# A change to a kernel

A Trainium2 kernel in Tile for eight cores. Each change is traced through the code before it is run; then its result is given, and at the end why.

## The inputs

From the reference program:

~~~python
D_MODEL = 1024
BATCH = 1
SEQ = 512
DEPTH = 1
DEC_BATCH = 1
DEC_SEQ = 1024
PAST_LEN = 128
GRID_W = 64
HEAD_DIM = 64
A_HEADS = 8
A_KV_HEADS = 2
A_GROUP = A_HEADS // A_KV_HEADS
B_HEADS = 8
NA_ROWS_MAX = 8
NA_COLS = 16
Q_BLOCK = 128
D_FF = 4 * D_MODEL
ROPE_THETA = 10000.0
ALPHA = (2 * DEPTH) ** 0.25
BETA = (8 * DEPTH) ** -0.25
EPS = 1e-6
A_Q = A_HEADS * HEAD_DIM
A_KV = A_KV_HEADS * HEAD_DIM
B_W = B_HEADS * HEAD_DIM
N_IN = A_Q + 2 * A_KV + 3 * B_W + 2 * D_MODEL
SPLIT_POINTS = [A_Q, A_Q + A_KV, A_Q + 2 * A_KV, A_Q + 2 * A_KV + B_W,
                A_Q + 2 * A_KV + 2 * B_W, A_Q + 2 * A_KV + 3 * B_W,
                A_Q + 2 * A_KV + 3 * B_W + D_MODEL]
RPB_R = 2 * NA_ROWS_MAX - 1
RPB_C = 2 * NA_COLS - 1
kernel_name = "hybrid_gqa_natten_deepnorm_encoder"
_drawn_inputs = setup_float32
def setup_float32(seed: int = 0) -> dict:
    key = jax.random.key(0)
    ks = jax.random.split(key, 20)
    f32 = jnp.float32
    nrm = lambda k, shape, s: jax.random.normal(k, shape, f32) * s
    return {
        "x_prompt": nrm(ks[0], (BATCH, SEQ, D_MODEL), 1.0),
        "x_sample": nrm(ks[1], (DEC_BATCH, DEC_SEQ, D_MODEL), 1.0),
        "c_prompt": nrm(ks[2], (BATCH, D_MODEL), 1.0),
        "c_sample": nrm(ks[3], (DEC_BATCH, D_MODEL), 1.0),
        "w_ada": nrm(ks[4], (DEPTH, D_MODEL, 6 * D_MODEL), 0.5 * D_MODEL ** -0.5),
        "b_ada": nrm(ks[5], (DEPTH, 6 * D_MODEL), 0.02),
        "w_in": nrm(ks[6], (DEPTH, D_MODEL, N_IN), D_MODEL ** -0.5),
        "q_norm_a": 1.0 + nrm(ks[7], (DEPTH, HEAD_DIM), 0.05),
        "k_norm_a": 1.0 + nrm(ks[8], (DEPTH, HEAD_DIM), 0.05),
        "rpb_b": nrm(ks[9], (DEPTH, B_HEADS, RPB_R, RPB_C), 0.1),
        "w_out_a": nrm(ks[10], (DEPTH, A_Q, D_MODEL), A_Q ** -0.5),
        "w_out_b": nrm(ks[11], (DEPTH, B_W, D_MODEL), B_W ** -0.5),
        "w_out": nrm(ks[12], (DEPTH, D_MODEL, D_MODEL), BETA * D_MODEL ** -0.5),
        "ln_mix_g": 1.0 + nrm(ks[13], (DEPTH, D_MODEL), 0.05),
        "ln_mix_b": nrm(ks[14], (DEPTH, D_MODEL), 0.02),
        "w_ff1": nrm(ks[15], (DEPTH, D_MODEL, D_FF), D_MODEL ** -0.5),
        "w_ff2": nrm(ks[16], (DEPTH, D_FF, D_MODEL), BETA * D_FF ** -0.5),
        "ln_ff_g": 1.0 + nrm(ks[17], (DEPTH, D_MODEL), 0.05),
        "ln_ff_b": nrm(ks[18], (DEPTH, D_MODEL), 0.02),
    }
def setup_float32(seed=0):
    import zlib
    import numpy as np
    out = dict(_drawn_inputs(seed))
    spreads = {}
    factors = {'q_norm_a': 8.0, 'k_norm_a': 8.0, 'rpb_b': 8.0, 'ln_mix_b': 2.807, 'ln_ff_b': 2.909}
    for name, (base, spread) in spreads.items():
        noise = np.random.default_rng([zlib.crc32(name.encode()), seed]).standard_normal(out[name].shape)
        drawn = base * np.exp(spread * noise) if base else spread * noise
        out[name] = __import__('jax').numpy.asarray(drawn.astype(out[name].dtype))
    for name, factor in factors.items():
        out[name] = (out[name] * factor).astype(out[name].dtype)
    return out
def setup_inputs():
    return {k: jnp.asarray(v).astype(jnp.bfloat16) for k, v in setup_float32(0).items()}
~~~

## The kernel

This version passes the check below. Parts that the changes do not touch are left out, as marked.

~~~python
import numpy as np
import ml_dtypes
from concourse import mybir
import concourse.bass as bass
A = mybir.AluOpType
AF = mybir.ActivationFunctionType
AX = mybir.AxisListType.X
BF = mybir.dt.bfloat16
FH = mybir.dt.float16
F32 = mybir.dt.float32
W8 = ("core_a", "core_b", "hbm")
EPS = 1e-6
ALPHA = 2.0 ** 0.25
NEG = -1e30
def input_shard_spec():
    return {
        "x_sample": (None, W8, None),
        "x_prompt": (None, W8, None),
        "w_ada": (None, W8, None),
        "c_prompt": (None, W8),
        "c_sample": (None, W8),
        "rpb_b": (None, W8, None, None),
    }
# ... lines 24 to 41 left out
def _rope():
    out = np.zeros((8, 128, 2, 192), np.float16)
    inv = 1.0 / (10000.0 ** (np.arange(16) * 2.0 / 32))
    for r in range(8):
        t = np.concatenate([np.arange(128) + 128 * r, np.arange(64) + 64 * r])
        ang = np.concatenate([(t // 64)[:, None] * inv[None], (t % 64)[:, None] * inv[None]], -1)
        for d in range(64):
            co, si = np.cos(ang[:, d // 2]), np.sin(ang[:, d // 2])
            for h in (0, 64):
                out[r, d + h, 0] = co
                out[r, d + h, 1] = si if d % 2 == 0 else -si
    return out
def kernel(tc, ins, outs):
    nc = tc.nc
    G = [list(range(8))]
# ... lines 57 to 59 left out
    V, S, P, T = nc.vector, nc.scalar, nc.gpsimd, nc.tensor
    with tc.sbuf_pool(name="sb", bufs=1) as sb, tc.psum_pool(name="pp", bufs=1) as pp, \
            tc.manual_schedule(engines={mybir.EngineType.SP}):
        def st(shape, dt, name, tag=None, bufs=1):
            return sb.tile(shape, dt, name=name, tag=tag or name, bufs=bufs)
        cnt = [0]
        PB = {"S": 3, "ST": 2, "mm": 1, "O": 2}
        def ps(tag):
            cnt[0] += 1
            return pp.tile([128, 512], F32, name=f"ps{cnt[0]}", tag=tag, bufs=PB[tag])
        def mm(out, l, r, start=True, stop=True):
            return T.matmul(out, l, r, start=start, stop=stop, skip_group_check=True)
        rr = [0]
        def evac(out, in_, scale=None, eng=None):
            rr[0] += 1
            e = eng or ("act" if rr[0] % 2 else "dve")
            if e == "act":
                S.activation(out, in_, AF.Copy, scale=1.0 if scale is None else scale)
            elif scale is None:
                V.tensor_copy(out, in_)
            else:
                V.tensor_scalar(out=out, in0=in_, scalar1=float(scale), scalar2=None, op0=A.mult)
        eps = st([128, 1], F32, "eps")
        V.memset(eps[:], EPS)
        S.preload_act_table_set("natural_log_exp_and_others")
        wada1 = st([128, 4096], BF, "wada1", tag="w", bufs=12)
        wada2 = st([128, 4096], BF, "wada2", tag="w", bufs=12)
        cc_ = st([128, 2], BF, "cc_")
        xs = st([128, 1024], BF, "xs")
        xp = st([64, 1024], BF, "xp")
        cst = st([128, 832], BF, "cst")
        rope = st([128, 2, 192], FH, "rope")
# ... lines 92 to 95 left out
        nc.scalar.dma_start(out=cc_[:, 1:2], in_=ins["c_prompt"][0].rearrange("(p o) -> p o", o=1))
        nc.sync.dma_start(out=xs[:], in_=ins["x_sample"][0])
        nc.scalar.dma_start(out=cst[:, 0:128], in_=cst_d[:, 0:128])
        nc.scalar.dma_start(out=wada1[:, 0:2048], in_=ins["w_ada"][0][:, 0:2048])
        nc.sync.dma_start(out=xp[:], in_=ins["x_prompt"][0])
        nc.sync.dma_start(out=rows[0:48], in_=ins["b_ada"][0].rearrange("(a b) -> a b", b=128))
        nc.scalar.dma_start(out=cst[:, 128:832], in_=cst_d[:, 128:832])
        nc.gpsimd.dma_start(out=rpb[0:15], in_=ins["rpb_b"][0, 0])
        nc.gpsimd.dma_start(out=rope[:], in_=rope_d[bass.ds(pid, 1)].rearrange("o p a b -> (o p) a b"))
        for i, nm in enumerate(["q_norm_a", "k_norm_a"]):
            nc.gpsimd.dma_start(out=rows[48 + i:49 + i].rearrange("p (j d) -> p j d", j=2),
                              in_=ins[nm][0:1].unsqueeze(1).to_broadcast([1, 2, 64]))
        ident = cst[:, 0:128]
        ones_d = cst[:, 384:512]
        NB = 12
        wch = {}
        pieces = []
        def wload(key, view, width=4096):
            t = sb.tile([128, 4096], BF, name=f"w_{key}", tag="w", bufs=NB)
# ... lines 115 to 118 left out
            for a, b in ((0, hk), (hk, k)):
                i = nc.sync.dma_start(out=tv[:, a:b], in_=view[:, a:b])
                if len(pieces) >= 2:
                    tc.add_manual_dep(i.ins, pieces[-2].ins.name,
                                      mybir.DependencyInfo(mybir.DependencyClass.Sync, mybir.DependencyReason.DATA),
                                      reason="")
                pieces.append(i)
            wch[key] = tv
        win_v = ins["w_in"][0].rearrange("(k p) n -> p k n", p=128)
        def load_win(j):
            wload(f"in{j}", win_v[:, :, 512 * j:min(4352, 512 * j + 512)])
# ... lines 130 to 137 left out
        XU = st([128, 2, 8, 192], BF, "XU")
        xT, uT = XU[:, 0], XU[:, 1]
        xa = st([128, 8, 192], BF, "xa")
        pcol = st([128, 50], F32, "pcol")
        gcol = st([128, 32], BF, "gcol")
        gcolf = st([128, 32], F32, "gcolf")
        BB = st([128, 960], BF, "BB")
        BU = st([128, 512], BF, "BU")
        raw = st([64, 15, 64], BF, "raw", tag="nb", bufs=2)
        rq = st([128, 2, 192], FH, "rq")
        rk = st([128, 2, 192], FH, "rk")
# ... lines 149 to 153 left out
        ms1 = st([128, 32], F32, "ms1")
        md1 = st([128, 8, 32], F32, "md1")
        mod1 = st([128, 16, 2], F32, "mod1")
        rp4 = st([128, 64], BF, "rp4")
        P.memset(rp4[:], 0.0)
        def tr8(src, n, tag="S"):
            t = ps(tag)
            tb = t[:].bitcast(BF)
            for k in range(8):
                T.transpose(tb[:, n * k:n * k + n], src[0:n, 128 * k:128 * k + 128], ident[0:n, 0:n])
            return tb[:, 0:8 * n].rearrange("p (k n) -> p k n", k=8)
        wz = st([128, 512], BF, "wz", tag="npT", bufs=3)
        V.memset(wz[:], 0.0)
        def warm(n):
            t = ps("mm")
            for i in range(n):
                mm(t[:], wz[:, 0:128], wz[:])
        def startup():
            S.activation(ce[:], cc_[:], AF.Exp, scale=-1.0)
            V.tensor_scalar(out=ce[:], in0=ce[:], scalar1=1.0, scalar2=None, op0=A.add)
            V.reciprocal(out=cf[:], in_=ce[:])
            V.tensor_tensor(out=cs[:], in0=cc_[:], in1=cf[:], op=A.mult)
            warm(10)
            m1 = ps("mm")
            for i in range(16):
                mm(m1[:, 2 * i:2 * i + 2], wada1[:, 128 * i:128 * i + 128], cs[:])
            bs = st([128, 2, 6], F32, "bs")
            mv = st([128, 2], F32, "mv")
            rs_ = st([128, 1], F32, "rs_")
            xhs = st([128, 1024], BF, "xhs")
            xhp = st([64, 1024], BF, "xhp")
            pst = st([64, 4], F32, "pst")
            for j in range(2):
                V.bn_stats(out=bs[:, j], in_=xs[:, 512 * j:512 * j + 512])
            V.bn_aggr(out=mv[:], in_=bs[:].rearrange("p a b -> p (a b)"))
            c1 = V.tensor_copy(ms1[:], m1[:, 0:32])
            tc.add_manual_dep(in1b.ins, c1.ins.name,
                              mybir.DependencyInfo(mybir.DependencyClass.Sync, mybir.DependencyReason.DATA), reason="")
            with tc.collective(replica_groups=G, shared_outs=[md1[:]], sems=1) as cc:
                inc = cc.remote_dma_broadcast_einops(md1[:], ms1[:], remote_sem=cc.sems[0], repeat="R p f -> S p R f")
                cc.wait_inc(cc.sems[0], inc, acquire=[md1[:]])
            S.activation(rs_[:], mv[:, 1:2], AF.Ln, bias=eps[:])
            S.activation(rs_[:], rs_[:], AF.Exp, scale=-0.5)
            S.activation(xhp[:], xp[:], AF.Identity, accum_out=pst[:, 0:1])
            V.tensor_scalar(out=xhs[:], in0=xs[:], scalar1=mv[:, 0:1], scalar2=rs_[:], op0=A.subtract, op1=A.mult)
            V.tensor_scalar(out=pst[:, 0:1], in0=pst[:, 0:1], scalar1=-1.0 / 1024, scalar2=None, op0=A.mult)
            S.activation(xhp[:], xp[:], AF.Square, bias=pst[:, 0:1], accum_out=pst[:, 1:2])
            S.activation(pst[:, 2:3], pst[:, 1:2], AF.Ln, scale=1.0 / 1024, bias=eps[0:64])
            S.activation(pst[:, 2:3], pst[:, 2:3], AF.Exp, scale=-0.5)
            warm(2)
            h = tr8(xhs, 128)
            V.tensor_copy(xT[:, :, 0:128], h)
            pc = ps("O")
            pcb = pc[:].bitcast(BF)
            T.transpose(pcb[:, 0:50], rows[0:50], ident[0:50, 0:50])
            V.tensor_copy(pcol[:], pcb[:, 0:50])
            V.tensor_scalar(out=pcol[:, 8:24], in0=pcol[:, 8:24], scalar1=1.0, scalar2=None, op0=A.add)
            V.tensor_scalar(out=pcol[:, 32:48], in0=pcol[:, 32:48], scalar1=1.0, scalar2=None, op0=A.add)
            rx = tr8(xs, 128, "ST")
            V.tensor_scalar(out=xhp[:], in0=xp[:], scalar1=pst[:, 0:1], scalar2=pst[:, 2:3], op0=A.add, op1=A.mult)
            rxp = tr8(xp, 64, "ST")
            h = tr8(xhp, 64)
            V.tensor_copy(xT[:, :, 128:192], h)
            t = ps("O")
            T.transpose(t[:].bitcast(BF)[0:31, 0:15], rpb[0:15, 0:31], ident[0:15, 0:15])
            for i in range(4):
                V.tensor_copy(rp4[32 * i:32 * i + 31, 15 * i:15 * i + 15], t[:].bitcast(BF)[0:31, 0:15])
            bm = bias_mm()
            V.tensor_reduce(out=mod1[:], in_=md1[:].rearrange("p r (t c) -> p t c r", c=2), axis=AX, op=A.add)
            V.tensor_tensor(out=mod1[:], in0=mod1[:], in1=pcol[:, 0:16].unsqueeze(2).to_broadcast([128, 16, 2]), op=A.add)
            for k in range(8):
                V.tensor_scalar(out=uT[:, k, 0:128], in0=xT[:, k, 0:128], scalar1=mod1[:, 8 + k, 0:1],
                                scalar2=mod1[:, k, 0:1], op0=A.mult, op1=A.add)
                if k < 5:
                    S.activation(uT[:, k, 128:192], xT[:, k, 128:192], AF.Identity, scale=mod1[:, 8 + k, 1:2],
                                 bias=mod1[:, k, 1:2])
                else:
                    P.tensor_scalar(out=uT[:, k, 128:192], in0=xT[:, k, 128:192], scalar1=mod1[:, 8 + k, 1:2],
                                    scalar2=mod1[:, k, 1:2], op0=A.mult, op1=A.add)
            for hf in range(2):
                S.activation(raw[:, :, 32 * hf:32 * hf + 32], bm[hf][0:64, 0:480].rearrange("p (c r) -> p r c", r=15), AF.Copy)
            S.activation(xa[:, :, 0:128], rx, AF.Copy, scale=ALPHA)
            S.activation(xa[:, :, 128:192], rxp, AF.Copy, scale=ALPHA)
            V.tensor_scalar(out=rk[:], in0=rope[:], scalar1=pcol[:, 49:50], scalar2=None, op0=A.mult)
            V.tensor_scalar(out=rq[:], in0=rope[:], scalar1=pcol[:, 48:49], scalar2=0.125, op0=A.mult, op1=A.mult)
        def bias_mm():
            r_ = []
            for hf in range(2):
                t = ps("O")
                for c in range(8):
                    c0 = 32 * hf + 4 * c
                    mm(t[0:64, 60 * c:60 * c + 60], cst[:, 512 + 63 - c0:512 + 127 - c0], rp4[:, 0:60])
                r_.append(t)
            return r_
        def bias_tables():
            mk = cst[0:64, 640:704].unsqueeze(1)
            V.tensor_tensor(out=bbv[0:64], in0=raw[:], in1=mk.to_broadcast([64, 15, 64]), op=A.add)
            V.tensor_copy(bbv[64:128, 1:15], bbv[0:64, 0:14])
            V.tensor_copy(buv[0:64], bbv[0:64, 3:11])
            V.tensor_copy(buv[64:128], bbv[0:64, 3:11])
        def gparams():
            pc = ps("O")
            pcb = pc[:].bitcast(BF)
            T.transpose(pcb[:, 0:32], rows2[0:32], ident[0:32, 0:32])
            S.activation(gcol[:], pcb[:, 0:32], AF.Copy)
            S.activation(gcolf[:], pcb[:, 0:32], AF.Copy)
        P.memset(BB[64:128, 0:64], 0.0)
        SQK = st([128, 2, 8, 192], FH, "SQK")
        sQA, sKA = SQK[0:64, 0], SQK[0:64, 1]
        sQB = st([128, 8, 192], BF, "sQB")
        sKB = st([128, 8, 192], BF, "sKB")
        sV = st([128, 8, 192], BF, "sV")
        qa_s = st([128, 1024], FH, "qa_s")
        qa_p = st([128, 512], FH, "qa_p")
        ka_s = st([128, 1024], FH, "ka_s")
        ka_p = st([128, 512], FH, "ka_p")
        for t_, v_ in ((qa_s, 0.0), (qa_p, 0.0), (ka_s, 256.0), (ka_p, 256.0)):
            V.memset(t_[64:128], v_)
        qb_s = st([128, 1024], BF, "qb_s")
# ... lines 273 to 278 left out
        NM = st([128, 12, 65], FH, "NM")
        V.memset(NM[:], 0.0)
        mxs = st([128, 12, 2], F32, "mxs")
        oSA = st([128, 8, 64], BF, "oSA", tag="md1")
        oSB = st([128, 8, 64], BF, "oSB")
        oPA = st([64, 8, 64], BF, "oPA")
# ... lines 285 to 288 left out
        VT = st([128, 19, 129], BF, "VT")
# ... lines 290 to 293 left out
        def proj(i, tag=None, t=None, k0=0, k1=8):
            if t is None:
                pcy[0] += 1
                t = ps(tag or ("ST", "ST", "mm", "S")[pcy[0] % 4])
            ch = wch[f"in{i // 4}"]
            c = (i % 4) * 128
            for k in range(k0, k1):
                mm(t[:, 0:192], ch[:, k, c:c + 128], uT[:, k], start=(k == 0), stop=(k == 7))
            return t
        rst = {}
        def ropeA(i):
            t = proj(i)
            sq = st([128, 192], BF, f"sq{i}", tag="sq", bufs=2)
            S.activation(sq[:], t[:, 0:192], AF.Square)
            rst[i] = [t, sq]
        def ropeB(i):
            t, sq = rst[i]
            r = ps("O")
            mm(r[:, 0:192], cst[:, 256:384], sq[:])
            rl = st([128, 192], F32, f"rl{i}", tag="rl", bufs=2)
            S.activation(rl[:], r[:, 0:192], AF.Ln, bias=eps[:])
            S.activation(rl[:], rl[:], AF.Exp, scale=-0.5)
            qn = st([128, 192], FH, f"qn{i}", tag="qn", bufs=2)
            V.tensor_tensor(out=qn[:], in0=t[:, 0:192], in1=rl[:], op=A.mult)
            ab = st([128, 2, 192], FH, f"ab{i}", tag="ab", bufs=2)
            tab = rk if i == 4 else rq
            V.tensor_tensor(out=ab[:], in0=qn[:].unsqueeze(1).to_broadcast([128, 2, 192]), in1=tab[:], op=A.mult)
            rst[i] = ab
        def ropeC(i):
            ab = rst[i]
            o = [ps("S"), ps("S")]
            for m_, st_ in ((0, True), (1, False)):
                for h in range(2):
                    c_ = (128, 704)[h] + 64 * m_
                    mm(o[h][0:64, 0:192], cst[:, c_:c_ + 64], ab[:, m_], start=st_, stop=not st_)
            for h in range(2):
                if i == 4:
                    evac(sKA[:, 4 * h], o[h][0:64, 0:192], eng="act")
                    V.tensor_copy(sKA[:, 4 * h + 1:4 * h + 4], sKA[:, 4 * h].unsqueeze(1).to_broadcast([64, 3, 192]))
                else:
                    evac(sQA[:, 2 * i + h], o[h][0:64, 0:192], eng=("act", "dve")[h])
        def bproj(j):
            dst, b, scale = (sQB, 6, 0.125) if j < 4 else (sKB, 10, None)
            t = proj(b + j % 4)
            e = ("act", "dve")[j % 2]
            evac(dst[64:128, 2 * (j % 4)], t[0:64, 0:192], scale, eng=e)
            evac(dst[64:128, 2 * (j % 4) + 1], t[64:128, 0:192], scale, eng=e)
        def vproj(j):
            if j == 0:
                t = proj(5)
                for g_ in range(2):
                    evac(sV[0:64, 4 * g_], t[64 * g_:64 * g_ + 64, 0:192], eng="act")
                    V.tensor_copy(sV[0:64, 4 * g_ + 1:4 * g_ + 4], sV[0:64, 4 * g_].unsqueeze(1).to_broadcast([64, 3, 192]))
            else:
                t = proj(13 + j)
                for g_ in range(2):
                    evac(sV[64:128, 2 * (j - 1) + g_], t[64 * g_:64 * g_ + 64, 0:192], eng=("act", "dve")[j % 2])
        def a2a(pairs):
            outs_ = [d for d, _ in pairs]
            with tc.collective(replica_groups=G, shared_outs=outs_, sems=len(pairs)) as cc:
                incs = []
                for i, (d, s_) in enumerate(pairs):
                    incs.append(cc.remote_dma_broadcast_einops(d, s_, remote_sem=cc.sems[i], rearrange="R p S f -> S p R f"))
                for i, (d, s_) in enumerate(pairs):
                    cc.wait_inc(cc.sems[i], incs[i], acquire=[d])
        def r8(ap):
            return ap.rearrange("p (r f) -> p r f", r=8)
        KD = {"p": (qa_p, ka_p, qb_p, kb_p, 4, 8), "s": (qa_s, ka_s, qb_s, kb_s, 8, 0)}
        def gS(kind, t, j):
            q, k, _, _, nkt, b = KD[kind]
            ix = b + t
            s_ = ps("S")
            mm(s_[:], q[:, 128 * t:128 * t + 128], k[:, 512 * j:512 * j + 512])
            V.tensor_reduce(out=mxs[:, ix, j:j + 1], in_=s_[:], axis=AX, op=A.max)
            if kind == "s" and j == 1:
                V.tensor_tensor(out=mxs[:, ix, 0:1], in0=mxs[:, ix, 0:1], in1=mxs[:, ix, 1:2], op=A.max)
            if kind == "p" or j == 1:
                V.tensor_scalar(out=NM[:, ix, 64:65], in0=mxs[:, ix, 0:1], scalar1=-1.0 / 256, scalar2=None, op0=A.mult)
        def gN(kind, h):
            q, b = KD[kind][0], KD[kind][5]
            t = ps("O")
            for j in range(4):
                mm(t[0:65, 128 * j:128 * j + 128], NM[:, b + 4 * h + j], ident)
            S.activation(q[64:65, 512 * h:512 * h + 512], t[64:65, :], AF.Copy)
        pts = {}
        def gT(kind, h, j):
            q, k = KD[kind][0:2]
            if j == 0:
                pts[kind, h] = st([128, 8, 512], BF, f"pt{kind}{h}", tag="pt", bufs=2)
            s_ = ps("ST")
            mm(s_[:], k[:, 128 * j:128 * j + 128], q[:, 512 * h:512 * h + 512])
            S.activation(pts[kind, h][:, j], s_[:], AF.Exp)
        def o_dst(sd, pd, kind, t):
            if kind == "s":
                return [(slice(0, 128), sd[:, t])]
            return [(slice(0, 64), pd[:, 2 * t]), (slice(64, 128), pd[:, 2 * t + 1])]
# ... lines 390 to 428 left out
        def nprep0():
            V.memset(qb_s[0:64], 0.0)
            V.memset(qb_p[0:64], 0.0)
            V.memset(kb_p[0:64], 0.0)
            V.memset(kb_s[0:64, 960:1024], 0.0)
        def nprep():
            lo = qb_s[0:64].rearrange("p (t h c) -> p t h c", t=8, h=2)[:, 2:6, 1]
            hi = qb_s[64:128].rearrange("p (t h c) -> p t h c", t=8, h=2)[:, 2:6, 1]
            V.tensor_copy(lo, hi)
            V.memset(hi, 0.0)
            V.tensor_copy(kb_s[0:64, 0:960], kb_s[64:128, 64:1024])
        nst = {}
        def win(kind, t):
            r = 2 * t
            rows_ = 16 if kind == "s" else 8
            return r, min(max(r - 4, 0), rows_ - 8), min(max(r - 3, 0), rows_ - 8)
# ... lines 445 to 448 left out
            s_ = ps("S")
# ... lines 450 to 460 left out
        def nE(kind, t):
            ix = KD[kind][5] + t
            p_ = st([128, 512], BF, f"np{ix}", tag="np", bufs=4)
            S.activation(p_[:], nst[ix][:], AF.Exp, bias=nbm[:, ix, 1:2], accum_out=nbm[:, ix, 2:3])
            nst[ix] = p_
        def nT(kind, t):
            ix = KD[kind][5] + t
            tp_ = ps("O")
            tb = tp_[:].bitcast(BF)
            for j in range(4):
                T.transpose(tb[:, 128 * j:128 * j + 128], nst[ix][:, 128 * j:128 * j + 128], ident)
            pT = st([128, 512], BF, f"npT{ix}", tag="npT", bufs=3)
            evac(pT[:], tb[:, 0:512], eng=("act", "dve")[t % 2])
            nst[ix] = pT
        def nPV(kind, t):
# ... lines 476 to 492 left out
            if kind == "s" and not diff:
                V.tensor_tensor(out=oSB[:, t:t + 2], in0=ov[:, :, 0], in1=rb.to_broadcast([128, 2, 64]), op=A.mult)
            else:
                for o_ in range(2):
                    sl = slice(64 * o_, 64 * o_ + 64)
                    if kind == "s":
                        d = oSB[sl, t:t + 2]
                    else:
                        d = oPB[:, 2 * t:2 * t + 4].rearrange("p (t o) d -> p o t d", o=2)[:, o_]
                    V.tensor_tensor(out=d, in0=ov[sl, :, o_ if diff else 0], in1=rb[sl].to_broadcast([64, 2, 64]), op=A.mult)
        ms2 = st([128, 64], F32, "ms2")
        md2 = st([128, 8, 64], F32, "md2", tag="xhs")
        mod2 = st([128, 32, 2], F32, "mod2")
        def mod2_send():
            m2 = ps("O")
            for i in range(32):
                mm(m2[:, 2 * i:2 * i + 2], wada2[:, 128 * i:128 * i + 128], cs[:])
            V.tensor_copy(ms2[:], m2[:, 0:64])
            with tc.collective(replica_groups=G, shared_outs=[md2[:]], sems=1) as cc:
                inc = cc.remote_dma_broadcast_einops(md2[:], ms2[:], remote_sem=cc.sems[0], repeat="R p f -> S p R f")
                cc.wait_inc(cc.sems[0], inc, acquire=[md2[:]])
        def mod2_recv():
            V.tensor_reduce(out=mod2[:], in_=md2[:].rearrange("p r (t c) -> p t c r", c=2), axis=AX, op=A.add)
            V.tensor_tensor(out=mod2[:], in0=mod2[:], in1=pcol[:, 16:48].unsqueeze(2).to_broadcast([128, 32, 2]), op=A.add)
            V.tensor_scalar(out=mod2[:, 0:8], in0=mod2[:, 0:8], scalar1=0.5, scalar2=None, op0=A.mult)
        gps = {}
        def gate(i, hf):
            if hf == 0:
                gps[i] = proj(18 + i, "mm", None, 0, 4)
            else:
                t = proj(18 + i, None, gps[i], 4, 8)
                S.activation(tg[:, i], t[:, 0:192], AF.Tanh, scale=0.5)
        def kview(w, r0, r1, c0, c1):
            return ins[w][0][r0:r1, c0:c1].rearrange("(k p) n -> p k n", p=128)
        for j in range(6, 9):
            load_win(j)
# ... lines 529 to 535 left out
        def at(i, f, *a):
            slots[i].append((f, a))
        D = [("g", "p", t, 0) for t in range(4)]
        g8 = [("g", "s", t, j) for t in range(8) for j in range(2)]
# ... lines 540 to 566 left out
            at(40, gPV, "s", 1, t)
        at(20, a2a, [(r8(oaP[:]), oPA[:]), (r8(obP[:]), oPB[:])])
        at(12, mod2_send)
        at(3, nprep)
        at(24, mod2_recv)
        at(28, gparams)
        fill = [(vproj, (j,)) for j in range(5)] + [(a2a, ([(r8(v_s[:]), sV[:, :, 0:128]), (r8(v_p[:]), sV[:, :, 128:192])],))]
        fill += [(gate, (i, hf)) for i in range(16) for hf in range(2)]
        with tc.manual_schedule(engines={mybir.EngineType.PE, mybir.EngineType.Activation, mybir.EngineType.DVE}):
            startup()
            with nc.named_scope("qkv"):
                ropeA(4)
                bproj(0)
                bproj(1)
                ropeB(4)
                vproj(0)
                ropeA(0)
                ropeA(1)
                ropeC(4)
                ropeB(0)
                ropeA(2)
                ropeB(1)
                ropeC(0)
                ropeA(3)
                ropeB(2)
                ropeC(1)
                bproj(2)
                ropeB(3)
                ropeC(2)
                bproj(3)
                bproj(4)
                ropeC(3)
                a2a([(r8(ka_s[0:64]), sKA[:, :, 0:128]), (r8(qa_s[0:64]), sQA[:, :, 0:128]),
                     (r8(ka_p[0:64]), sKA[:, :, 128:192]), (r8(qa_p[0:64]), sQA[:, :, 128:192])])
                bias_tables()
                nprep0()
                for j in range(5, 8):
                    bproj(j)
                a2a([(r8(qb_s[64:128]), sQB[64:128, :, 0:128]), (r8(kb_s[64:128]), sKB[64:128, :, 0:128]),
                     (r8(qb_p[64:128]), sQB[64:128, :, 128:192]), (r8(kb_p[64:128]), sKB[64:128, :, 128:192])])
                vproj(1)
                vproj(2)
            fill = fill[3:]
            fi = 0
            for i, sl in enumerate(slots):
                n = 3 if i == 1 else 99 if i == 39 else 0 if 2 <= i < 8 else 1
                for _ in range(n):
                    if fi < len(fill):
                        f, a_ = fill[fi]
                        fi += 1
                        with nc.named_scope("F_" + f.__name__):
                            f(*a_)
                for f, a_ in sl:
                    with nc.named_scope(f.__name__):
                        f(*a_)
            oaS = st([128, 512], BF, "oaS", tag="qb_p")
            obS = st([128, 512], BF, "obS", tag="kb_p")
            with nc.named_scope("a2aOs"):
                a2a([(r8(oaS[:]), oSA[:]), (r8(obS[:]), oSB[:])])
            S.preload_act_table_set("natural_log_exp_and_others")
            for j in range(8):
                wload(f"f1{j}", kview("w_ff1", 0, 1024, 512 * j, 512 * j + 512))
            for j in range(8):
                wload(f"f2{j}", kview("w_ff2", 512 * j, 512 * j + 512, 0, 1024))
            cyc = [0]
            def dps():
                cyc[0] += 1
                return ps(("S", "ST", "S", "mm", "S", "ST")[cyc[0] % 6])
            H_ = [st([128, 4096], BF, f"H{i}", tag="pt", bufs=2) for i in range(2)]
            OT_ = [h_[:, 3072:3840].rearrange("p (k n) -> p k n", k=4) for h_ in H_]
            H_ = [h_[:, 0:3072].rearrange("p (k n) -> p k n", k=16) for h_ in H_]
            mix = st([128, 8, 192], BF, "mix", tag="sV")
            Y1 = st([128, 8, 2, 192], BF, "Y1", tag="XU")
            X1 = st([128, 8, 2, 192], BF, "X1", tag="SQK")
            xn = st([128, 8, 192], BF, "xn")
            x1a = st([128, 8, 192], BF, "x1a", tag="sQB")
            u2 = st([128, 8, 192], BF, "u2", tag="sKB")
            m2b = st([128, 16, 2], BF, "m2b")
            GR = {"p": (128, 64, 1), "s": (0, 128, 0), "s0": (0, 64, 0), "s1": (64, 64, 0)}
            def H(i, sl):
                return H_[i // 16][:, i % 16, sl]
            def gsl(grp):
                c0, n, ci = GR[grp]
                return slice(c0, c0 + n), n, ci
            stp = {}
            def stat(grp, y, k):
                sl, n, ci = gsl(grp)
                if k == 0:
                    stp[grp] = ps("O")
                mm(stp[grp][:, 0:2 * n], ones_d, y[:, k, :, sl], start=(k == 0), stop=(k == 7))
            def sqr(y, k, sl):
                S.activation(y[:, k, 1, sl], y[:, k, 0, sl], AF.Square)
            def bn_(col, n):
                return col.unsqueeze(2).to_broadcast([128, 8, n])
            def ln_steps(grp, y, out, gcols, bcols, gf, bf_):
                sl, n, ci = gsl(grp)
                cnt[0] += 1
                u = cnt[0]
                mu = st([128, 128], BF, f"mu{u}", tag="mu", bufs=2)
                mf = st([128, 128], F32, f"mf{u}", tag="mf", bufs=1)
                va = st([128, 128], F32, f"va{u}", tag="va", bufs=2)
                rb = st([128, 128], BF, f"rb{u}", tag="rb", bufs=2)
                def s1():
                    t, t2 = stp[grp][:, 0:n], stp[grp][:, n:2 * n]
                    S.activation(mf[:, 0:n], t[:, 0:n], AF.Square)
                    V.tensor_copy(mu[:, 0:n], t[:, 0:n])
                    V.tensor_tensor(out=va[:, 0:n], in0=t2[:, 0:n], in1=mf[:, 0:n], op=A.subtract)
                def hv(h):
                    return slice(4 * h, 4 * h + 4)
                def b4(ap):
                    return ap[:, 0:n].unsqueeze(1).to_broadcast([128, 4, n])
                def s2(h):
                    if h == 0:
                        S.activation(va[:, 0:n], va[:, 0:n], AF.Ln, bias=eps[:])
                        S.activation(rb[:, 0:n], va[:, 0:n], AF.Exp, scale=-0.5)
                    V.tensor_tensor(out=xn[:, hv(h), sl], in0=y[:, hv(h), 0, sl], in1=b4(mu), op=A.subtract)
                def s3(h):
                    V.tensor_tensor(out=xn[:, hv(h), sl], in0=xn[:, hv(h), sl], in1=b4(rb), op=A.mult)
                def s4(h):
                    for k in (2 * h, 2 * h + 1):
                        S.activation(out[:, k, sl], xn[:, k, sl], AF.Identity, scale=gf[:, k:k + 1], bias=bf_[:, k:k + 1])
                    if h == 0:
                        V.tensor_tensor(out=xn[:, 4:8, sl], in0=xn[:, 4:8, sl], in1=gcols[:, 4:8].unsqueeze(2).to_broadcast([128, 4, n]), op=A.mult)
                    else:
                        V.tensor_tensor(out=out[:, 4:8, sl], in0=xn[:, 4:8, sl], in1=bcols[:, 4:8].unsqueeze(2).to_broadcast([128, 4, n]), op=A.add)
                return [s1] + [lambda f=f, h=h: f(h) for f in (s2, s3, s4) for h in range(2)]
            def mid_steps(grp):
                sl, n, ci = gsl(grp)
                a_ = ln_steps(grp, Y1, X1[:, :, 0], gcol[:, 0:8], gcol[:, 8:16], gcolf[:, 0:8], gcolf[:, 8:16])
                def q(h):
                    if h == 0:
                        S.activation(X1[:, 0:4, 1, sl], X1[:, 0:4, 0, sl], AF.Square)
                    else:
                        V.tensor_tensor(out=X1[:, 4:8, 1, sl], in0=X1[:, 4:8, 0, sl], in1=X1[:, 4:8, 0, sl], op=A.mult)
                        P.tensor_scalar(out=x1a[:, :, sl], in0=X1[:, :, 0, sl], scalar1=ALPHA, scalar2=None, op0=A.mult)
                def m():
                    for k in range(8):
                        stat(grp, X1, k)
                b_ = ln_steps(grp, X1, u2, m2b[:, 8:16, ci], m2b[:, 0:8, ci], mod2[:, 16:24, ci], mod2[:, 8:16, ci])
                return a_ + [lambda: q(0), lambda: q(1)] + [m] + b_
            def attn_out(grp, oa, ob):
                sl, n, ci = gsl(grp)
                steps = []
                def tr():
                    for i, o in ((0, oa), (1, ob)):
                        t = dps()
                        tb = t[:].bitcast(BF)
                        for j in range(4):
                            T.transpose(tb[:, n * j:n * j + n], o[0:n, 128 * j:128 * j + 128], ident[0:n, 0:n])
                        evac(OT_[i][:, :, sl], tb[:, 0:4 * n].rearrange("p (j n) -> p j n", j=4), eng=("act", "dve")[i])
                lagk = 3 if n == 64 else 1
                def op(g4, i, j0, j1):
# ... lines 719 to 725 left out
                    if j1 < 4:
                        return
                    tt = st([128, 512], BF, f"t{i}{grp}{g4}", tag=("np", "npT")[i], bufs=(4, 3)[i])
                    opt[i] = tt[:, 0:4 * n].rearrange("p (j n) -> p j n", j=4)
                    V.scalar_tensor_tensor(out=opt[i], in0=tg[:, 8 * i + 4 * g4:8 * i + 4 * g4 + 4, sl], scalar=1.0,
                                           in1=opp[i][:, 0:4 * n].rearrange("p (j n) -> p j n", j=4), op0=A.add, op1=A.mult)
                    if i:
                        V.tensor_tensor(out=mix[:, 4 * g4:4 * g4 + 4, sl], in0=opt[0], in1=opt[1], op=A.add)
                def wo(f):
                    t = dps()
                    for k in range(8):
                        mm(t[:, 0:n], wch[f"wo{f // 4}"][:, k, 128 * (f % 4):128 * (f % 4) + 128], mix[:, k, sl], start=(k == 0), stop=(k == 7))
                    V.scalar_tensor_tensor(out=Y1[:, f, 0, sl], in0=t[:, 0:n], scalar=mod2[:, f, ci:ci + 1], in1=xa[:, f, sl], op0=A.mult, op1=A.add)
                    sqr(Y1, f, sl)
                    if f >= lagk:
                        stat(grp, Y1, f - lagk)
                def ws():
                    for k in range(8 - lagk, 8):
                        stat(grp, Y1, k)
                opp, opt = {}, {}
                ops = [lambda g4=g4, i=i, h=h: op(g4, i, 2 * h, 2 * h + 2) for g4 in range(2) for i in range(2) for h in range(2)]
                return [tr] + ops + [lambda f=f: wo(f) for f in range(8)], ws
            def ff1(grp):
                sl, n, ci = gsl(grp)
                def t1(i):
                    t = dps()
                    for k in range(8):
                        mm(t[:, 0:n], wch[f"f1{i // 4}"][:, k, 128 * (i % 4):128 * (i % 4) + 128], u2[:, k, sl], start=(k == 0), stop=(k == 7))
                    rl = st([128, 128], BF, f"rl{grp}{i}", tag="rlu", bufs=6)
                    S.activation(rl[:, 0:n], t[:, 0:n], AF.Relu)
                    if grp == "p" and i % 4 == 3:
                        S.activation(H(i, sl), rl[:, 0:n], AF.Square)
                    else:
                        V.tensor_tensor(out=H(i, sl), in0=rl[:, 0:n], in1=rl[:, 0:n], op=A.mult)
                return [lambda i=i: t1(i) for i in range(32)]
            def ff2(grp, row0, o_):
                sl, n, ci = gsl(grp)
                tt = [None]
                st8 = st([64, 8, 6], F32, f"st8{grp}", tag="st8", bufs=1)
                mv = st([64, 4], F32, f"fmv{grp}", tag="fmv", bufs=2)
                def tr(f):
                    if f == 0:
                        tt[0] = ps("O")[:].bitcast(BF)
                    T.transpose(tt[0][0:64, 128 * f:128 * f + 128], Y2[:, f, sl], ident)
                    V.bn_stats(out=st8[:, f], in_=tt[0][0:64, 128 * f:128 * f + 128])
                def t1(f):
                    t = dps()
                    for k in range(32):
                        mm(t[:, 0:n], wch[f"f2{k // 4}"][:, k % 4, 128 * f:128 * f + 128], H(k, sl), start=(k == 0), stop=(k == 31))
                    V.scalar_tensor_tensor(out=Y2[:, f, sl], in0=t[:, 0:n], scalar=mod2[:, 24 + f, ci:ci + 1], in1=x1a[:, f, sl], op0=A.mult, op1=A.add)
                    if f:
                        tr(f - 1)
                def fin():
                    tr(7)
                    V.bn_aggr(out=mv[:, 0:2], in_=st8[:].rearrange("p a b -> p (a b)"))
                    S.activation(mv[:, 2:3], mv[:, 1:2], AF.Ln, bias=eps[0:64])
                    S.activation(mv[:, 2:3], mv[:, 2:3], AF.Exp, scale=-0.5)
                    yc = st([64, 1024], BF, f"yc{grp}", tag="qa_s")
                    ysb = st([64, 1024], BF, f"ysb{grp}", tag="nb", bufs=2)
                    for hf in range(2):
                        c = slice(512 * hf, 512 * hf + 512)
                        V.scalar_tensor_tensor(out=yc[:, c], in0=tt[0][0:64, c], scalar=mv[:, 0:1], in1=gR[:, c], op0=A.subtract, op1=A.mult)
                    for hf in range(2):
                        c = slice(512 * hf, 512 * hf + 512)
                        V.scalar_tensor_tensor(out=ysb[:, c], in0=yc[:, c], scalar=mv[:, 2:3], in1=bR[:, c], op0=A.mult, op1=A.add)
                    ev = [sb.tile([64, 8, 512], BF, name=f"ev{grp}{hf}", tag="w", bufs=NB) for hf in range(2)]
                    with tc.collective(replica_groups=G, shared_outs=[ev[0][:], ev[1][:]], sems=2) as cc:
                        inc = [cc.remote_dma_broadcast_einops(ev[hf][:], ysb[:, 512 * hf:512 * hf + 512], remote_sem=cc.sems[hf],
                                                              repeat="R p f -> S p R f") for hf in range(2)]
                        for hf in range(2):
                            cc.wait_inc(cc.sems[hf], inc[hf], acquire=[ev[hf][:]])
                    tok = o_.shape[1] // 8
                    ov = o_[0].rearrange("(r p) d -> p r d", p=tok)
                    for hf in range(2):
                        nc.sync.dma_start(out=ov[row0:row0 + 64, :, 512 * hf:512 * hf + 512], in_=ev[hf][:])
                return [lambda f=f: t1(f) for f in range(8)], fin
            def run(name, main, side=()):
                side = list(side)
                for i, f in enumerate(main):
                    with nc.named_scope(name):
                        f()
                    for f2 in (side[i] if i < len(side) else ()):
                        with nc.named_scope(name + "_side"):
                            f2()
            V.tensor_copy(m2b[:], mod2[:, 8:24])
            main, tail_ = attn_out("p", oaP, obP)
            run("attn_out_p", main)
            main2, tail2 = attn_out("s", oaS, obS)
            m_ = mid_steps("p")
            run("attn_out_s", main2, [[tail_], [m_[0]], [m_[1]], [m_[2]], [m_[3]], [], [m_[4]], [], [],
                                      [m_[5], m_[6]], [m_[7], m_[8]], [], [m_[9]], [m_[10], m_[11]], [m_[12], m_[13]], [m_[14]], [m_[15], m_[16]]])
            m_ = mid_steps("s")
            m_ = [tail2] + m_[:9] + [None] * 3 + m_[9:]
            run("ff1_p", ff1("p"), [[f] if f else [] for f in m_])
            run("ff1_s", ff1("s"))
            Y2 = st([128, 8, 192], BF, "Y2", tag="XU")
            gR = st([64, 1024], BF, "gR", tag="qb_s")
            bR = st([64, 1024], BF, "bR", tag="kb_s")
            nc.sync.dma_start(out=gR[:], in_=ins["ln_ff_g"][0:1].to_broadcast([64, 1024]))
            nc.sync.dma_start(out=bR[:], in_=ins["ln_ff_b"][0:1].to_broadcast([64, 1024]))
            prev = []
            for grp, row0, o_ in (("s0", 0, outs[1]), ("s1", 64, outs[1]), ("p", 0, outs[0])):
                main, fin = ff2(grp, row0, o_)
                run("ff2_" + grp, main, [prev])
                prev = [fin]
            run("fin", prev)
~~~

## The check

Each version is built for the chip and then run in the instruction-level simulator with its race detector on. The run must end, and the outputs must be finite and agree with the reference within bounds. A version can fail by a data race, a semaphore race, a deadlock, NaN or inf, wrong values, a read of memory that it has not written, or a refusal by the build. The simulator fills memory that was never written with NaN and refuses most reads of bytes that still belong to an earlier tile. Tile gives a tile its slot at its first write; tiles of one tag take their slots in the order in which the code first writes them, while other ready work may be reordered; a deadlock over slots is found when the kernel is built. The race detector takes semaphore waits and drains, with what follows from them, as order. Queue order serves between TensorE's matmuls and transposes, except in the row-tile case below; on another engine it does not order a compute instruction's write after an earlier compute instruction's read, whatever the distance. It also counts as data races, when nothing orders them, two engines on one PSUM bank and 32-partition quadrant, reads included; two matmuls from different row tiles of one tiling mode into one bank and quadrant; and two Pool instructions in which different Q7 cores both read or both write the same 16 partitions, the cores being counted from each operand's start partition. A wait on an engine's compute instruction covers its earlier compute instructions. Most reads of SBUF or PSUM bytes last written under another tensor's name are refused, padding included.

## Change 1, to the kernel above

~~~diff
--- before.py
+++ after.py
@@ -168,6 +168,7 @@
             t = ps("mm")
             for i in range(n):
                 mm(t[:], wz[:, 0:128], wz[:])
+        rawx = []
         def startup():
             S.activation(ce[:], cc_[:], AF.Exp, scale=-1.0)
             V.tensor_scalar(out=ce[:], in0=ce[:], scalar1=1.0, scalar2=None, op0=A.add)
@@ -209,42 +210,37 @@
             V.tensor_copy(pcol[:], pcb[:, 0:50])
             V.tensor_scalar(out=pcol[:, 8:24], in0=pcol[:, 8:24], scalar1=1.0, scalar2=None, op0=A.add)
             V.tensor_scalar(out=pcol[:, 32:48], in0=pcol[:, 32:48], scalar1=1.0, scalar2=None, op0=A.add)
-            rx = tr8(xs, 128, "ST")
             V.tensor_scalar(out=xhp[:], in0=xp[:], scalar1=pst[:, 0:1], scalar2=pst[:, 2:3], op0=A.add, op1=A.mult)
-            rxp = tr8(xp, 64, "ST")
+            rx = tr8(xs, 128)
             h = tr8(xhp, 64)
-            V.tensor_copy(xT[:, :, 128:192], h)
+            rxp = tr8(xp, 64)
+            V.tensor_reduce(out=mod1[:], in_=md1[:].rearrange("p r (t c) -> p t c r", c=2), axis=AX, op=A.add)
+            V.tensor_tensor(out=mod1[:], in0=mod1[:], in1=pcol[:, 0:16].unsqueeze(2).to_broadcast([128, 16, 2]), op=A.add)
             t = ps("O")
             T.transpose(t[:].bitcast(BF)[0:31, 0:15], rpb[0:15, 0:31], ident[0:15, 0:15])
-            for i in range(4):
-                V.tensor_copy(rp4[32 * i:32 * i + 31, 15 * i:15 * i + 15], t[:].bitcast(BF)[0:31, 0:15])
-            bm = bias_mm()
-            V.tensor_reduce(out=mod1[:], in_=md1[:].rearrange("p r (t c) -> p t c r", c=2), axis=AX, op=A.add)
-            V.tensor_tensor(out=mod1[:], in0=mod1[:], in1=pcol[:, 0:16].unsqueeze(2).to_broadcast([128, 16, 2]), op=A.add)
             for k in range(8):
                 V.tensor_scalar(out=uT[:, k, 0:128], in0=xT[:, k, 0:128], scalar1=mod1[:, 8 + k, 0:1],
                                 scalar2=mod1[:, k, 0:1], op0=A.mult, op1=A.add)
+                if k == 0:
+                    V.tensor_copy(xT[:, :, 128:192], h)
                 if k < 5:
                     S.activation(uT[:, k, 128:192], xT[:, k, 128:192], AF.Identity, scale=mod1[:, 8 + k, 1:2],
                                  bias=mod1[:, k, 1:2])
                 else:
                     P.tensor_scalar(out=uT[:, k, 128:192], in0=xT[:, k, 128:192], scalar1=mod1[:, 8 + k, 1:2],
                                     scalar2=mod1[:, k, 1:2], op0=A.mult, op1=A.add)
-            for hf in range(2):
-                S.activation(raw[:, :, 32 * hf:32 * hf + 32], bm[hf][0:64, 0:480].rearrange("p (c r) -> p r c", r=15), AF.Copy)
-            S.activation(xa[:, :, 0:128], rx, AF.Copy, scale=ALPHA)
-            S.activation(xa[:, :, 128:192], rxp, AF.Copy, scale=ALPHA)
+            for i in range(4):
+                V.tensor_copy(rp4[32 * i:32 * i + 31, 15 * i:15 * i + 15], t[:].bitcast(BF)[0:31, 0:15])
+            rawx.extend((rx, rxp))
             V.tensor_scalar(out=rk[:], in0=rope[:], scalar1=pcol[:, 49:50], scalar2=None, op0=A.mult)
             V.tensor_scalar(out=rq[:], in0=rope[:], scalar1=pcol[:, 48:49], scalar2=0.125, op0=A.mult, op1=A.mult)
         def bias_mm():
-            r_ = []
             for hf in range(2):
                 t = ps("O")
                 for c in range(8):
                     c0 = 32 * hf + 4 * c
                     mm(t[0:64, 60 * c:60 * c + 60], cst[:, 512 + 63 - c0:512 + 127 - c0], rp4[:, 0:60])
-                r_.append(t)
-            return r_
+                S.activation(raw[:, :, 32 * hf:32 * hf + 32], t[0:64, 0:480].rearrange("p (c r) -> p r c", r=15), AF.Copy)
         def bias_tables():
             mk = cst[0:64, 640:704].unsqueeze(1)
             V.tensor_tensor(out=bbv[0:64], in0=raw[:], in1=mk.to_broadcast([64, 15, 64]), op=A.add)
@@ -579,6 +575,8 @@
                 bproj(0)
                 bproj(1)
                 ropeB(4)
+                S.activation(xa[:, :, 0:128], rawx[0], AF.Copy, scale=ALPHA)
+                S.activation(xa[:, :, 128:192], rawx[1], AF.Copy, scale=ALPHA)
                 vproj(0)
                 ropeA(0)
                 ropeA(1)
@@ -598,10 +596,11 @@
                 ropeC(3)
                 a2a([(r8(ka_s[0:64]), sKA[:, :, 0:128]), (r8(qa_s[0:64]), sQA[:, :, 0:128]),
                      (r8(ka_p[0:64]), sKA[:, :, 128:192]), (r8(qa_p[0:64]), sQA[:, :, 128:192])])
-                bias_tables()
+                bias_mm()
                 nprep0()
                 for j in range(5, 8):
                     bproj(j)
+                bias_tables()
                 a2a([(r8(qb_s[64:128]), sQB[64:128, :, 0:128]), (r8(kb_s[64:128]), sKB[64:128, :, 0:128]),
                      (r8(qb_p[64:128]), sQB[64:128, :, 128:192]), (r8(kb_p[64:128]), sKB[64:128, :, 128:192])])
                 vproj(1)
@@ -609,7 +608,7 @@
             fill = fill[3:]
             fi = 0
             for i, sl in enumerate(slots):
-                n = 3 if i == 1 else 99 if i == 39 else 0 if 2 <= i < 8 else 1
+                n = 3 if i == 1 else 99 if i == 39 else 0 if i in (2, 5) else 1
                 for _ in range(n):
                     if fi < len(fill):
                         f, a_ = fill[fi]
@@ -760,34 +759,37 @@
                 return [lambda i=i: t1(i) for i in range(32)]
             def ff2(grp, row0, o_):
                 sl, n, ci = gsl(grp)
+                gi = ("s0", "s1", "p").index(grp)
                 tt = [None]
                 st8 = st([64, 8, 6], F32, f"st8{grp}", tag="st8", bufs=1)
                 mv = st([64, 4], F32, f"fmv{grp}", tag="fmv", bufs=2)
                 def tr(f):
                     if f == 0:
                         tt[0] = ps("O")[:].bitcast(BF)
-                    T.transpose(tt[0][0:64, 128 * f:128 * f + 128], Y2[:, f, sl], ident)
+                    T.transpose(tt[0][:, 128 * f:128 * f + 128], Y2[:, gi, f], ident)
                     V.bn_stats(out=st8[:, f], in_=tt[0][0:64, 128 * f:128 * f + 128])
                 def t1(f):
                     t = dps()
                     for k in range(32):
                         mm(t[:, 0:n], wch[f"f2{k // 4}"][:, k % 4, 128 * f:128 * f + 128], H(k, sl), start=(k == 0), stop=(k == 31))
-                    V.scalar_tensor_tensor(out=Y2[:, f, sl], in0=t[:, 0:n], scalar=mod2[:, 24 + f, ci:ci + 1], in1=x1a[:, f, sl], op0=A.mult, op1=A.add)
+                    V.scalar_tensor_tensor(out=Y2[:, gi, f, 0:64], in0=t[:, 0:n], scalar=mod2[:, 24 + f, ci:ci + 1], in1=x1a[:, f, sl], op0=A.mult, op1=A.add)
                     if f:
                         tr(f - 1)
-                def fin():
+                yc = st([64, 1024], BF, f"yc{grp}", tag="qa_s")
+                ysb = st([64, 1024], BF, f"ysb{grp}", tag="nb", bufs=2)
+                C = [slice(0, 512), slice(512, 1024)]
+                def f0():
                     tr(7)
                     V.bn_aggr(out=mv[:, 0:2], in_=st8[:].rearrange("p a b -> p (a b)"))
                     S.activation(mv[:, 2:3], mv[:, 1:2], AF.Ln, bias=eps[0:64])
                     S.activation(mv[:, 2:3], mv[:, 2:3], AF.Exp, scale=-0.5)
-                    yc = st([64, 1024], BF, f"yc{grp}", tag="qa_s")
-                    ysb = st([64, 1024], BF, f"ysb{grp}", tag="nb", bufs=2)
-                    for hf in range(2):
-                        c = slice(512 * hf, 512 * hf + 512)
-                        V.scalar_tensor_tensor(out=yc[:, c], in0=tt[0][0:64, c], scalar=mv[:, 0:1], in1=gR[:, c], op0=A.subtract, op1=A.mult)
-                    for hf in range(2):
-                        c = slice(512 * hf, 512 * hf + 512)
-                        V.scalar_tensor_tensor(out=ysb[:, c], in0=yc[:, c], scalar=mv[:, 2:3], in1=bR[:, c], op0=A.mult, op1=A.add)
+                    V.scalar_tensor_tensor(out=mv[:, 3:4], in0=mv[:, 0:1], scalar=-1.0, in1=mv[:, 2:3], op0=A.mult, op1=A.mult)
+                def f1(h):
+                    S.activation(yc[:, C[h]], tt[0][0:64, C[h]], AF.Identity, scale=mv[:, 2:3], bias=mv[:, 3:4])
+                def f2(h):
+                    V.tensor_tensor(out=yc[:, C[h]], in0=yc[:, C[h]], in1=gR[:, C[h]], op=A.mult)
+                    V.tensor_tensor(out=ysb[:, C[h]], in0=yc[:, C[h]], in1=bR[:, C[h]], op=A.add)
+                def f3():
                     ev = [sb.tile([64, 8, 512], BF, name=f"ev{grp}{hf}", tag="w", bufs=NB) for hf in range(2)]
                     with tc.collective(replica_groups=G, shared_outs=[ev[0][:], ev[1][:]], sems=2) as cc:
                         inc = [cc.remote_dma_broadcast_einops(ev[hf][:], ysb[:, 512 * hf:512 * hf + 512], remote_sem=cc.sems[hf],
@@ -798,7 +800,7 @@
                     ov = o_[0].rearrange("(r p) d -> p r d", p=tok)
                     for hf in range(2):
                         nc.sync.dma_start(out=ov[row0:row0 + 64, :, 512 * hf:512 * hf + 512], in_=ev[hf][:])
-                return [lambda f=f: t1(f) for f in range(8)], fin
+                return [lambda f=f: t1(f) for f in range(8)], [[f0], [lambda: f1(0)], [lambda: f1(1), lambda: f2(0)], [lambda: f2(1), f3]]
             def run(name, main, side=()):
                 side = list(side)
                 for i, f in enumerate(main):
@@ -818,7 +820,8 @@
             m_ = [tail2] + m_[:9] + [None] * 3 + m_[9:]
             run("ff1_p", ff1("p"), [[f] if f else [] for f in m_])
             run("ff1_s", ff1("s"))
-            Y2 = st([128, 8, 192], BF, "Y2", tag="XU")
+            Y2 = st([128, 3, 8, 128], BF, "Y2", tag="XU")
+            V.memset(Y2[:, :, :, 64:128], 0.0)
             gR = st([64, 1024], BF, "gR", tag="qb_s")
             bR = st([64, 1024], BF, "bR", tag="kb_s")
             nc.sync.dma_start(out=gR[:], in_=ins["ln_ff_g"][0:1].to_broadcast([64, 1024]))
@@ -826,6 +829,6 @@
             prev = []
             for grp, row0, o_ in (("s0", 0, outs[1]), ("s1", 64, outs[1]), ("p", 0, outs[0])):
                 main, fin = ff2(grp, row0, o_)
-                run("ff2_" + grp, main, [prev])
-                prev = [fin]
-            run("fin", prev)
+                run("ff2_" + grp, main, prev)
+                prev = fin
+            run("fin", [f for l_ in prev for f in l_])
~~~

### Trace

1. The diff, hunk by hunk.
   - `rawx = []` is new.
   - startup: `rx`, `rxp` move from tag "ST" (2 banks) to "S" (3 banks). The md1 reduction and `mod1` move ahead of the uT loop, the second `xT` copy moves inside it at `k == 0`, and the rp4 copies move after it. The bias matmuls and xa copies leave startup.
   - `bias_mm` evacuates each "O" tile into `raw` itself. It is called before `nprep0`, and `bias_tables` follows `bproj(7)`.
   - The xa copies follow `ropeB(4)`.
   - Fill counts: zero only for slots 2 and 5.
   - ff2: Y2 becomes [128,3,8,128] with a zeroed upper half, transposes are 128x128, and the tail becomes f0, f1, f2, f3 spread over four side positions. yc and ysb are created earlier.

2. "S" banks in startup. Order of first writes: xhs transpose (h1), rx, xhp transpose (h2), rxp. Three banks go to h1, rx, h2. Can rxp get one? h1's reader `V.tensor_copy(xT[:, :, 0:128], h)` precedes it in DVE order and needs nothing later, so rxp takes that bank. No cycle here.

3. rx and rxp then stay live until after `ropeB(4)`. Does a projection in between starve? `proj` picks from `("ST", "ST", "mm", "S")[pcy[0] % 4]`; the initial value of `pcy` is left out. ropeA(4), bproj(0), bproj(1) are three consecutive trips of a cycle of four, so at most one asks for "S". h2 is released by the copy at `k == 0`, which precedes every uT those projections read. One bank is therefore free. `ropeB(4)` takes "O", where `pc` is released by the pcol copy.
   Must the request take rx's bank by rotation? That would hang: PE would wait for ACT's xa copy, which stands behind ropeB(4)'s Ln, which waits for a later PE matmul. Tile allocates from a pool of free slots, so h2's bank is taken. vproj(0) comes after the xa copies. Closed.

4. `V.tensor_copy(xT[:, :, 128:192], h)` at k=0 precedes the first `S.activation(uT[:, k, 128:192], ...)`. Trips 0-4 run on ACT, 5-7 on Pool, all reading SBUF, and Tile places the waits across engines. `mod1` reads md1, filled by the collective acquired earlier, and pcol, written and incremented before it. The local send reads only ms1, copied earlier on DVE, so likely no core waits on its own later work. Closed.

5. rp4: Pool's memset, then four DVE copies from `t[:].bitcast(BF)[0:31, 0:15]`, now after the uT loop. `t` holds the second "O" bank; its reader depends on nothing in the qkv block. The partition starts 0, 32, 64, 96 are unchanged. First reader of rp4 is `bias_mm`, much later. Closed.

6. `bias_mm`: for hf=0, eight matmuls write columns 0-479 of a 64-partition bank, and ACT reads exactly `t[0:64, 0:480]`; hf=1 repeats in the other "O" bank. Each group starts and stops at once, so the clearing of bits described on the Trainium skill's PSUM page hurts no open sum. The cst slice ends at 639 for c0=0 and starts at 515 for c0=60, inside 832. Raw columns 0:32 and 32:64 cover all 64 before `bias_tables` reads `raw[:]`. raw's tag "nb" has two slots and its first write is still ahead of the printed ysb tiles; other users in the left-out lines are unseen. bbv and buv are complete before the slot loop. Closed.

7. Fill. After `fill[3:]`: vproj(3) in slot 0; vproj(4), a2a, gate(0,0) in slot 1. Formerly gate(0,1) came in slot 8, so the single "mm" bank was held through 1-7, then 9, 11 and so on. Now gate(0,1) is in slot 3, gate(1,0) in 4, gate(1,1) in 6, gate(2,0) in 7, gate(2,1) in 8, gate(3,0) in 9. The bank is held over 1-2, 4-5, 7, 9, 11: a subset of the former spans. Could a left-out slot function need "mm" inside? Every new held span was held in the version that passes. Five gates' halves after slot 1 are placed by slot 8, and the last falls in slot 34, before a use of `tg`. Weights: in4 and in5 serve the early gates and, with wada1, wada2 and in0-in3, sit within the 12 slots, needing no release by mod2_send in slot 12. Closed on the printed lines.

8. Y2 space: 3*8*128*2 = 6144 bytes, equal to XU's 2*8*192*2 = 6144. Its first write is `V.memset(Y2[:, :, :, 64:128], 0.0)`, after ff1_s; Y1's last readers are in the "s" mid steps inside ff1_p. Closed.

9. Could the 128-wide transpose read unwritten bytes? `Y2[:, gi, f]` has columns 0-63 from `scalar_tensor_tensor` with n=64 (s0, s1, p all have n=64; gi = 0, 1, 2) and 64-127 from the memset. `tr(f - 1)` follows the write of f-1, and f0 does tr(7). Output [128,128] bf16 at 128f ends at 1024, which is the 2 KiB bank. Runs are even and word-aligned, as the PSUM page of the Trainium skill demands of 2-byte transposes. bn_stats reads rows 0-63; Tile serializes it against the next transpose in that bank. Closed.

10. Overlap of groups. s1: t1(0); f0 of s0; t1(1) with tr(0) of s1, a second "O" bank; f1(0); t1(2); f1(1), f2(0); t1(3); f2(1), f3. Two "O" tiles are live, bufs 2. At p's tr(0), s0's bank was freed by its f1(1). st8 has one slot: s0's bn_aggr in f0 precedes s1's first bn_stats in tr(0). Closed.

11. f0's new line yields mv[:,3] = (-mean)*rstd from mv[:,0] and mv[:,2], both [64,1] from partition 0. f1 computes rstd*y - mean*rstd on ACT from PSUM, with per-partition fp32 scale and bias: legal. f2 multiplies by gR in place over identical elements and adds bR; the value equals the former (y-mean)*g*rstd+b up to one more bf16 rounding. Half 0's f2 follows f1(0), half 1's follows f1(1), and f3 sends ysb after both. yc is one slot: s0's f2(1) comes before s1's f1(0). The name `f2` inside `run` is local to it, and the lambdas bind ff2's own. Closed.

12. ev: two tiles per group in "w". With f1 weights finished and eight f2 tiles, four slots remain for s0 and s1; p's pair uses released ones. The SP stores keep their order. `run("fin", ...)` flattens the last four lists, so all six stores are issued.

13. No fault was found. The riskiest access is bproj's "S" request while rx and rxp are held; h2's release at `k == 0` closes it, given free-slot allocation. The extra rounding is small. The forecast is a pass, with a slot deadlock as the remaining possibility.

Verdict before the run: it passes the check (chance of passing: 86 in 100).

### Result

The version passed the check.

## Why change 1 passed

A near version read memory that it had not written, or went out of bounds:

~~~text
concourse.bass_interp.WorkerFailure: Worker process crashed during simulation: 1 (exit code 1), 2 (exit code 1), 3 (exit code 1), 7 (exit code 1), 8 (exit code 1)
Worker 1 raised RuntimeError: Attempt to read data for sbuf tensor XU_148 (id: 23) accessed memory that's uninitialized
(The other workers' errors are in this exception's `raised`, and on stderr.)
~~~

From that version to this one:

~~~diff
--- before.py
+++ after.py
@@ -222,5 +222,5 @@
                 V.tensor_scalar(out=uT[:, k, 0:128], in0=xT[:, k, 0:128], scalar1=mod1[:, 8 + k, 0:1],
                                 scalar2=mod1[:, k, 0:1], op0=A.mult, op1=A.add)
-                if k == 1:
+                if k == 0:
                     V.tensor_copy(xT[:, :, 128:192], h)
                 if k < 5:
~~~

The version holds because `V.tensor_copy(xT[:, :, 128:192], h)` now sits inside the uT loop yet still comes before its first reader. At k = 0 the loop writes `uT[:, 0, 0:128]`, which of xT reads only `xT[:, 0, 0:128]`, filled earlier from the xhs transpose. The copy follows and fills columns 128:192 for all eight k. Only then does `S.activation(uT[:, k, 128:192], xT[:, k, 128:192], ...)` read them. Tile records that write-then-read across engines and places the wait.

The near version differs only in `if k == 1`. There the k = 0 activation is issued before any write to `xT[:, 0, 128:192]`. Tile orders conflicting accesses in the sequence the code makes them, so a later write cannot supply an earlier read. The message does not name the instruction, but between the two places of the copy the k = 0 activation is the only read of columns 128:192.

The deciding rule is the check's, shown by the message: for most reads, bytes must be written before the code's first read. The former code met it by copying before the loop.

On a chip. No chip run of this version is shown, and a pass in the simulator leaves that open.

The trace in hindsight. The forecast was right. Step 4 decided it: the copy "precedes the first" ACT read of the prompt columns. Step 13 instead ranked the "S" slot as riskiest, a different place from the near version's fault.

Step 3 is false in "which precedes every uT those projections read": `uT[:, 0, 0:128]` is written just before the copy. Seven of the eight sample writes and all eight prompt writes follow it, so its conclusion stands. Step 1 is false in "move ahead of the uT loop": the md1 reduction and `mod1` already stood before that loop, and what they move ahead of is the second `xT` copy, the rpb transpose, the rp4 copies and the bias matmuls.

Step 3 also rests on free-slot allocation; its count of at most one "S" request in three trips holds for any start of `pcy`. Steps 6 and 7 leave "nb" users, slot functions and wload order unseen. The pass settles that no slot deadlock arises and that values stay within bounds.

To carry over. When a tile's fill is moved into a loop that reads it, check that within the first trip the write precedes every read of those columns on every engine, since Tile keeps the code's order of write and read.
